# A change to a kernel

A Trainium2 kernel in Tile. Each change is traced through the code before it is run; then its result is given, and at the end why.

## The inputs

From the reference program:

~~~python
D_MODEL = 2048
BATCH = 1
SEQ = 512
DEPTH = 2
NORM_EPS = 1e-6
BLOCK = 128
LRU_WIDTH = 1024
LRU_BLOCKS = 8
LRU_BLOCK_DIM = LRU_WIDTH // LRU_BLOCKS
CONV_WIDTH = 4
LRU_C = 8.0
SWA_Q_HEADS = 16
SWA_KV_HEADS = 2
SWA_HEAD_DIM = 64
SWA_GROUP = SWA_Q_HEADS // SWA_KV_HEADS
SWA_WIDTH = SWA_Q_HEADS * SWA_HEAD_DIM
SWA_KV_WIDTH = SWA_KV_HEADS * SWA_HEAD_DIM
WINDOW = 128
EVEN_SPLITS = [LRU_WIDTH, LRU_WIDTH, SWA_WIDTH, SWA_KV_WIDTH, SWA_KV_WIDTH, SWA_WIDTH]
EVEN_IN = sum(EVEN_SPLITS)
EVEN_MIX = LRU_WIDTH + SWA_WIDTH
MLA_HEADS = 8
MLA_Q_RANK = 768
MLA_KV_RANK = 512
MLA_NOPE = 128
MLA_ROPE = 64
MLA_V = 128
MLA_WIDTH = MLA_HEADS * MLA_V
ROPE_THETA = 10000.0
DIFF_HEADS = 8
DIFF_QK = 64
DIFF_V = 2 * DIFF_QK
DIFF_QK_WIDTH = DIFF_HEADS * 2 * DIFF_QK
DIFF_WIDTH = DIFF_HEADS * DIFF_V
DIFF_LAYER_IDX = 1
DIFF_LAMBDA_INIT = 0.8 - 0.6 * math.exp(-0.3 * DIFF_LAYER_IDX)
ODD_IN = sum(ODD_SPLITS)
ODD_MIX = MLA_WIDTH + DIFF_WIDTH
~~~

The reference program's inputs, by name, type and shape:

~~~text
x: float32 [1, 512, 2048]
norm_gains: float32 [2, 2048]
final_norm_gain: float32 [2048]
l0_w_in: float32 [2048, 4352]
l0_conv_w: float32 [4, 1024]
l0_conv_b: float32 [1024]
l0_gate_x_w: float32 [8, 128, 128]
l0_gate_x_b: float32 [8, 128]
l0_gate_a_w: float32 [8, 128, 128]
l0_gate_a_b: float32 [8, 128]
l0_lru_lambda: float32 [1024]
l0_sinks: float32 [16]
l0_w_out: float32 [2048, 2048]
l1_w_in: float32 [2048, 6464]
l1_q_norm: float32 [768]
l1_w_uq: float32 [768, 1536]
l1_kv_norm: float32 [512]
l1_w_ukv: float32 [512, 2048]
l1_lambda_q1: float32 [64]
l1_lambda_k1: float32 [64]
l1_lambda_q2: float32 [64]
l1_lambda_k2: float32 [64]
l1_subln: float32 [128]
l1_w_out: float32 [2048, 2048]
~~~

## The kernel

This version passes the check below.

~~~python
import math
from contextlib import ExitStack
import numpy as np
import concourse.bass as bass
from concourse import mybir
from concourse._compat import with_exitstack
F32 = mybir.dt.float32
F32R = mybir.dt.float32r
AF = mybir.ActivationFunctionType
ALU = mybir.AluOpType
AX = mybir.AxisListType
P = 128
S = 512
D = 2048
KT = D // P
NB = S // P
EPS = 1e-6
NEG = -1e30
LAMBDA_INIT = 0.8 - 0.6 * math.exp(-0.3)
NSLOT = 76
DEBUG = False
MANUAL = {mybir.EngineType.PE, mybir.EngineType.Activation, mybir.EngineType.DVE}
C_G0, C_G1, C_GF = 0, 16, 32
C_CW = 48
C_CB = C_CW + 32
C_GXB = C_CB + 8
C_GAB = C_GXB + 8
C_LAM = C_GAB + 8
C_SINK = C_LAM + 8
C_QN = C_SINK + 16
C_KVN = C_QN + 6
C_SUB = C_KVN + 4
C_SGN = C_SUB + 1
C_DL = C_SGN + 1
NSM = C_DL + 256
class Interleave:
    def __init__(self):
        self.now = 0.0
        self.tasks = []
        self.n = 0
        self.busy = False
        self.forced = 0.0
        self.pace = 1.0
    def spawn(self, gen, delay=0.0):
        self.n += 1
        self.tasks.append((self.now + delay, self.n, gen))
    def _run(self, task):
        self.tasks.remove(task)
        try:
            d = next(task[2])
        except StopIteration:
            return
        self.tasks.append((self.now + d * self.pace, task[1], task[2]))
    def tick(self):
        if self.busy:
            return
        self.busy = True
        while True:
            ready = [t for t in self.tasks if t[0] <= self.now]
            if not ready:
                break
            self._run(min(ready, key=lambda t: t[:2]))
        self.busy = False
    def until(self, cond):
        while not cond():
            t = min(self.tasks, key=lambda t: t[:2])
            if t[0] > self.now:
                self.forced += t[0] - self.now
                self.now = t[0]
            self._run(t)
@with_exitstack
def trunk_kernel(ctx: ExitStack, tc, xT, w0, w0o, wg, w1, wuq, wuk, wuv, w1o, small, cst, outT):
    nc = tc.nc
    pe, act, dve, pool = nc.tensor, nc.scalar, nc.vector, nc.gpsimd
    cp = ctx.enter_context(tc.tile_pool(name="const", bufs=1))
    wp = ctx.enter_context(tc.tile_pool(name="wts", bufs=3))
    gp = ctx.enter_context(tc.tile_pool(name="gatew", bufs=2))
    bp = ctx.enter_context(tc.tile_pool(name="work", bufs=NSLOT))
    tp = ctx.enter_context(tc.tile_pool(name="tiny", bufs=24))
    ps = ctx.enter_context(tc.tile_pool(name="psum", bufs=2, space=bass.MemoryType.PSUM))
    E = mybir.EngineType
    if MANUAL:
        ctx.enter_context(tc.manual_schedule(engines=MANUAL))
    dp = ctx.enter_context(tc.tile_pool(name="scratch", bufs=1, space=bass.MemoryType.DRAM))
    il = Interleave()
    cnt = [0]
    def nm(s):
        cnt[0] += 1
        return f"{s}_{cnt[0]}"
    def wk(name, dt=F32):
        return bp.tile([P, S], dt, name=nm(name), tag="w")
    def tiny(n, name="t"):
        return tp.tile([P, n], F32, name=nm(name), tag="tiny")
    def bank(tag, name):
        return ps.tile([P, S], F32, name=nm(name), tag=tag, bufs=2)
    def mm(out, lhsT, rhs, start, stop):
        n = 1
        for d in rhs.shape[1:]:
            n *= d
        if rhs.dtype == F32R:
            il.now += n * 0.42e-3 if n >= 256 else 0.213
        else:
            il.now += n * 1.67e-3 + 0.005
        pe.matmul(out, lhsT, rhs, start=start, stop=stop, skip_group_check=True)
    def transpose(out, in_):
        il.now += 0.142
        pe.transpose(out, in_, ident)
    def high(dst, src):
        act.activation(dst, src, AF.Copy)
    def low(dst, src, h):
        dve.tensor_tensor(dst, src, h.bitcast(F32), ALU.subtract)
    def split(src, gain=None):
        h = wk("sh", F32R)
        l = wk("sl", F32R)
        if gain is None:
            high(h, src)
            low(l, src, h)
        else:
            act.activation(h, src, AF.Identity, scale=gain)
            dve.scalar_tensor_tensor(l, src, gain, h.bitcast(F32), ALU.mult, ALU.subtract)
        return h, l
    def mm3(out, wh, wl, x, start, stop):
        mm(out, wh, x[0], start, False)
        mm(out, wh, x[1], False, False)
        mm(out, wl, x[0], False, stop)
    pieces = []
    state = {"dma": 0, "split": 0}
    class Piece:
        def __init__(self, src, n, kept=False):
            self.src, self.n, self.kept = src, n, kept
            self.i = len(pieces)
            pieces.append(self)
        def load(self):
            self.raw = wp.tile([P, 1024], F32, name=nm("wr"), tag="wr")
            nc.sync.dma_start(self.raw[:, : self.n], self.src)
        def split(self):
            n = self.n
            if self.kept:
                self.parts = [split(self.raw[:, i : i + S]) for i in range(0, n, S)]
            else:
                h = wp.tile([P, 1024], F32R, name=nm("wh"), tag="wh")
                high(h[:, :n], self.raw[:, :n])
                l = wp.tile([P, 1024], F32R, name=nm("wl"), tag="wl")
                low(l[:, :n], self.raw[:, :n], h[:, :n])
                self.parts = [(h[:, i : i + S], l[:, i : i + S]) for i in range(0, n, S)]
            self.raw = None
        def ready(self):
            last = len(pieces) - 1
            while state["split"] <= min(self.i + 1, last):
                while state["dma"] <= min(state["split"] + 2, last):
                    pieces[state["dma"]].load()
                    state["dma"] += 1
                pieces[state["split"]].split()
                state["split"] += 1
        def get(self, off, n):
            h, l = self.parts[off // S]
            return h[:, off % S : off % S + n], l[:, off % S : off % S + n]
    jobs = []
    class Job:
        def __init__(self, parts, X, done, pre=None, norm=None, tag="mm", block=None, half=None):
            self.parts, self.X, self.done, self.pre, self.norm = parts, X, done, pre, norm
            self.tag, self.block, self.half = tag, block, half
            self.acc = None
            jobs.append(self)
        def step(self, j):
            pc, off, k = self.parts[j]
            pc.ready()
            il.until(lambda: self.X[k] is not None)
            x = self.X[k]
            out = self.acc
            start, stop = j == 0, j == len(self.parts) - 1
            if self.block is None:
                wh, wl = pc.get(off, P)
                if self.half is not None:
                    c = slice(256 * self.half, 256 * self.half + 256)
                    out, x = out[:, c], (x[0][:, c], x[1][:, c])
                mm3(out, wh, wl, x, start, stop)
            else:
                c = slice(self.block * P, (self.block + 1) * P)
                mm3(out, x[0][:, c], x[1][:, c], pc.get(off, S), start, stop)
            il.tick()
        def begin(self):
            if self.pre:
                self.pre()
            if self.acc is None:
                self.acc = bank(self.tag, "acc")
        def end(self):
            acc = self.acc
            if self.norm is None or self.norm.r is not None:
                self.done(acc)
            else:
                def wait():
                    while self.norm.r is None:
                        yield 0.5
                    self.done(acc)
                il.spawn(wait())
            il.tick()
        def run(self):
            self.begin()
            for j in range(len(self.parts)):
                self.step(j)
            self.end()
    def run_pair(a, b, n):
        m = len(a.parts) - n
        for j in (a, b):
            j.begin()
            for i in range(m):
                j.step(i)
        for j in (a, b):
            for i in range(m, m + n):
                j.step(i)
            j.end()
    def big_parts(wt, m, kept=False):
        parts = []
        for hf in range(2):
            pc = Piece(wt[m, hf], 1024, kept)
            parts += [(pc, j * P, hf * 8 + j) for j in range(8)]
        return parts
    def big_job(wt, m, X, done, pre=None, norm=None):
        return Job(big_parts(wt, m), X, done, pre, norm)
    def column_rstd(parts, n, rc, cols=None):
        cols = cols or range(NB)
        t = bank("pt", "rc")
        k = len(cols)
        for i, c in enumerate(cols):
            for j, s in enumerate(parts):
                mm(t[:, i : i + 1], s[:, c * P : (c + 1) * P], ones[:, 0:1], j == 0, j == len(parts) - 1)
        dve.tensor_scalar(rc, t[:, :k], 1.0 / n, EPS, ALU.mult, ALU.add)
        pool.tensor_tensor(rc, rc, nhalf[:, 0:1].to_broadcast([P, k]), ALU.pow)
    def broadcast(rc, k, out):
        rh = tp.tile([P, k], F32R, name=nm("rh"), tag="tinyr")
        rl = tp.tile([P, k], F32R, name=nm("rl"), tag="tinyr")
        dve.tensor_copy(rh, rc)
        low(rl, rc, rh)
        t = bank("pt", "rb")[:, : k * P]
        dgs = []
        for r in (rh, rl):
            dg = wk("dg", F32R)[:, : k * P]
            dve.tensor_tensor(dg.rearrange("p (b q) -> p b q", b=k),
                              ident.unsqueeze(1).to_broadcast([P, k, P]),
                              r.bitcast(F32).unsqueeze(2).to_broadcast([P, k, P]), ALU.mult)
            dgs.append(dg)
        yield 1.5
        mm(t, onesr, dgs[0], True, False)
        mm(t, onesr, dgs[1], False, True)
        out.append(t)
    class Norm:
        def __init__(self, n):
            self.acc, self.n, self.r = None, n, None
        def add(self, src):
            if self.acc is None:
                self.acc = wk("ss")
                act.activation(self.acc, src, AF.Square)
            else:
                sq = wk("sq")
                act.activation(sq, src, AF.Square)
                dve.tensor_tensor(self.acc, self.acc, sq, ALU.add)
        def finish(self):
            out = []
            self.col = cp.tile([P, NB], F32, name=nm("rcol"))
            column_rstd([self.acc], self.n, self.col)
            yield 2.0
            yield from broadcast(self.col, NB, out)
            yield 0.8
            r = wk("rstd")
            act.activation(r, out[0], AF.Copy)
            self.r = r
            self.acc = None
    sm = cp.tile([P, NSM], F32, name="sm")
    cc = cp.tile([P, 2 * P + 2 * P + S + 2 * S], F32, name="cc")
    ident = cc[:, 0:P]
    ones = cc[:, P : 2 * P]
    smask = cc[:, 2 * P : 4 * P]
    cmask = cc[:, 4 * P : 4 * P + S]
    cosT = cc[:, 4 * P + S : 4 * P + 2 * S]
    sinT = cc[:, 4 * P + 2 * S : 4 * P + 3 * S]
    nhalf = cp.tile([P, 1], F32, name="nhalf")
    pool.memset(nhalf, -0.5)
    onesr = cp.tile([P, P], F32R, name="onesr")
    g0 = cp.tile([P, KT], F32, name="g0")
    def col(c):
        return sm[:, c : c + 1]
    X0 = [None] * KT
    n0 = Norm(D)
    first = [bank("o", "acck"), bank("o", "accv")]
    W = {}
    def first_weights(m, q):
        raw = wk("fr")
        nc.sync.dma_start(raw, w0[m, q // 2][:, (q % 2) * S : (q % 2 + 1) * S])
        return raw
    pool.dma_start(g0, small[:, C_G0 : C_G0 + KT])
    xin = [None] * KT
    raws = {}
    def load_x(k):
        xin[k] = wk("xin")
        nc.sync.dma_start(xin[k], xT[k])
    raws[0, 0] = first_weights(0, 0)
    load_x(0)
    raws[1, 0] = first_weights(1, 0)
    for k in range(1, KT):
        if k % 4 == 3 and k < KT - 1:
            for m in range(2):
                raws[m, k // 4 + 1] = first_weights(m, k // 4 + 1)
        load_x(k)
    nc.sync.dma_start(sm, small)
    nc.sync.dma_start(cc, cst)
    def early(k):
        n0.add(xin[k])
        xin[k] = None
    for k in range(KT):
        if k % 4 == 0:
            W[0] = split(raws.pop((0, k // 4)))
        if k == 0:
            X0[k] = split(xin[k], g0[:, k : k + 1])
        if k % 4 == 0:
            W[1] = split(raws.pop((1, k // 4)))
        if k:
            X0[k] = split(xin[k], g0[:, k : k + 1])
        c = slice((k % 4) * P, (k % 4 + 1) * P)
        for m in range(2):
            mm3(first[m], W[m][0][:, c], W[m][1][:, c], X0[k], k == 0, k == KT - 1)
        if k >= 4 and k % 2 == 0:
            early(k // 2 - 2)
    W.clear()
    def first_norm():
        high(onesr, ones)
        for k in range(KT):
            if xin[k] is not None:
                n0.add(xin[k])
                xin[k] = None
                yield 0.75
        yield 1.0
        yield from keys_values()
    sp4 = cp.tile([P, 8], F32, name="sp4")
    nsink = cp.tile([P, 16], F32, name="nsink")
    lam = cp.tile([P, 1], F32, name="lam")
    subs = cp.tile([P, 1], F32, name="subs")
    def parameters():
        lam8 = sm[:, C_LAM : C_LAM + 8]
        na = tiny(8)
        dve.tensor_scalar(na, lam8, -1.0, None, ALU.mult)
        ab = tiny(8)
        dve.tensor_tensor(ab, na, lam8, ALU.max)
        ey = tiny(8)
        act.activation(ey, ab, AF.Exp, scale=-1.0)
        s1 = tiny(8)
        dve.tensor_scalar(s1, ey, 2.0, None, ALU.add)
        s2 = tiny(8)
        dve.reciprocal(s2, s1)
        sr = tiny(8)
        dve.tensor_tensor(sr, ey, s2, ALU.mult)
        sq2 = tiny(8)
        dve.tensor_tensor(sq2, sr, sr, ALU.mult)
        hp = tiny(8)
        dve.tensor_scalar(hp, sq2, 1.0 / 19.0, 1.0 / 17.0, ALU.mult, ALU.add)
        for j in (15, 13, 11, 9, 7, 5, 3, 1):
            dve.tensor_tensor(hp, hp, sq2, ALU.mult)
            dve.tensor_scalar(hp, hp, 1.0 / j, None, ALU.add)
        dve.tensor_tensor(hp, hp, sr, ALU.mult)
        relu = tiny(8)
        dve.tensor_scalar(relu, na, 0.0, None, ALU.max)
        dve.scalar_tensor_tensor(sp4, hp, 2.0, relu, ALU.mult, ALU.add)
        dve.tensor_scalar(sp4, sp4, 4.0, None, ALU.mult)
        dve.tensor_scalar(nsink, sm[:, C_SINK : C_SINK + 16], -1.0, None, ALU.mult)
        dl = cp.tile([P, 64], F32, name="dl")
        lame = []
        for j in range(2):
            acc = tiny(1)
            c = C_DL + 128 * j
            dve.tensor_tensor_reduce(dl, sm[:, c : c + 64], sm[:, c + 64 : c + 128], 1.0, 0.0, ALU.mult, ALU.add, acc)
            e = tiny(1)
            act.activation(e, acc, AF.Exp)
            lame.append(e)
        dve.scalar_tensor_tensor(lam, lame[0], LAMBDA_INIT, lame[1], ALU.add, ALU.subtract)
        dve.tensor_scalar(subs, col(C_SUB), 1.0 - LAMBDA_INIT, None, ALU.mult)
        yield 0
    def evac(acc, norm, name):
        assert norm.r is not None
        z = wk(name)
        dve.tensor_tensor(z, acc, norm.r, ALU.mult)
        return z
    def stacks(z):
        a, b = wk("qa", F32R), wk("qb", F32R)
        high(a[0:64], z[0:64])
        high(b[64:128], z[64:128])
        low(a[64:128], z[0:64], a[0:64])
        low(b[0:64], z[64:128], b[64:128])
        return a, b
    def stacked_scores(out, q, hh, qs, kh, kl, ks):
        r = slice(64 * hh, 64 * hh + 64)
        mm(out, q[:, qs], kh[:, ks], True, False)
        mm(out, q[r, qs], kl[r, ks], False, True)
    kh, kl, vs = [None] * 2, [None] * 2, [None] * 2
    def keys_values():
        yield from n0.finish()
        kz = evac(first[0], n0, "kz")
        vz = evac(first[1], n0, "vz")
        first.clear()
        yield 1.5
        t = bank("pt", "vt")
        for n in range(NB):
            transpose(t[:, n * P : (n + 1) * P], vz[:, n * P : (n + 1) * P])
        for g in range(2):
            r, q = slice(64 * g, 64 * g + 64), slice(64 - 64 * g, 128 - 64 * g)
            kh[g], kl[g] = wk("kh", F32R), wk("kl", F32R)
            high(kh[g][r], kz[r])
            high(kh[g][q], kz[r])
            low(kl[g][r], kz[r], kh[g][r])
            low(kl[g][q], kz[r], kh[g][r])
        yield 1.0
        t3 = t.rearrange("p (n f) -> p n f", n=NB)
        for g in range(2):
            v = wk("vs", F32R)
            v3 = v.rearrange("p (n f) -> p n f", n=NB)
            f = slice(64 * g, 64 * g + 64)
            high(v3[:, :, 0:64], t3[:, :, f])
            low(v3[:, :, 64:128], t3[:, :, f], v3[:, :, 0:64])
            vs[g] = v
    Y0 = [None] * 16
    hs, os_, zg = {}, {}, {}
    def lru(t, xp, gw):
        xc = wk("xc")
        cw = [col(C_CW + 8 * j + t) for j in range(4)]
        dve.tensor_scalar(xc, xp[:, 0:S], cw[0], col(C_CB + t), ALU.mult, ALU.add)
        for j in range(1, 4):
            dve.scalar_tensor_tensor(xc, xp[:, j : j + S], cw[j], xc, ALU.mult, ALU.add)
        yield 4.0
        gi, th = wk("gi"), wk("th")
        xs = split(xc)
        gh = gp.tile([P, 2 * P], F32R, name=nm("gh"), tag="gh", bufs=1)
        gl = gp.tile([P, 2 * P], F32R, name=nm("gl"), tag="gl", bufs=1)
        high(gh, gw)
        low(gl, gw, gh)
        yield 3.0
        for j, (dst, b) in enumerate(((gi, C_GXB), (th, C_GAB))):
            a = bank("sc", "ga")
            mm3(a, gh[:, j * P : (j + 1) * P], gl[:, j * P : (j + 1) * P], xs, True, True)
            act.activation(dst, a, AF.Sigmoid, bias=col(b + t))
        yield 2.0
        act.activation(th, th, AF.Tanh, scale=sp4[:, t : t + 1])
        dve.scalar_tensor_tensor(gi, gi, 2.0, xc, ALU.mult, ALU.mult)
        yield 1.0
        rec = wk("rec")
        dve.tensor_scalar(rec, th, 1.0, None, ALU.add)
        dve.reciprocal(rec, rec)
        sq = wk("sqt")
        act.activation(sq, th, AF.Sqrt)
        yield 3.0
        dve.tensor_tensor(sq, sq, rec, ALU.mult)
        dve.tensor_scalar(rec, rec, 2.0, -1.0, ALU.mult, ALU.add)
        dve.tensor_tensor(gi, gi, sq, ALU.mult)
        h = wk("h")
        dve.tensor_tensor_scan(h, rec, gi, 0.0, ALU.mult, ALU.add)
        hs[t] = h
    def swa(t, z):
        g = t // 4
        q = stacks(z)
        yield 3.5
        negm, den, prs = [], [], []
        for hh in range(2):
            negm.append(tiny(4, "negm"))
            den.append(tiny(4, "den"))
            prs.append([None, None])
        for half in range(2):
            for hh in range(2):
                hd = 2 * t + hh
                sc = bank("sc", "sc").rearrange("p (a b) -> p a b", a=2)
                pr = wk("pr").rearrange("p (a b) -> p a b", a=2)
                prs[hh][half] = pr
                for i in range(2):
                    n = 2 * half + i
                    k0 = max(n - 1, 0) * P
                    stacked_scores(sc[:, i], q[hh], hh, slice(n * P, (n + 1) * P), kh[g], kl[g], slice(k0, k0 + 2 * P))
                for i in range(2):
                    n = 2 * half + i
                    w, mk = (P, smask[:, P:]) if n == 0 else (2 * P, smask)
                    c = slice(n, n + 1)
                    dve.tensor_tensor_reduce(pr[:, i, :w], sc[:, i, :w], mk, -0.125, nsink[:, hd : hd + 1],
                                             ALU.add, ALU.min, negm[hh][:, c])
                    act.activation(pr[:, i, :w], pr[:, i, :w], AF.Exp, scale=-1.0,
                                   bias=negm[hh][:, c], accum_out=den[hh][:, c])
                yield 1.2
        for hh in range(2):
            es = tiny(4, "es")
            act.activation(es, negm[hh], AF.Exp, bias=col(C_SINK + 2 * t + hh))
            dve.tensor_tensor(den[hh], den[hh], es, ALU.add)
            dve.reciprocal(den[hh], den[hh])
            for n in range(NB):
                w = P if n == 0 else 2 * P
                pr = prs[hh][n // 2]
                dve.tensor_scalar(pr[:, n % 2, :w], pr[:, n % 2, :w], den[hh][:, n : n + 1], None, ALU.mult)
        yield 3.0
        def block(hh, n, cur):
            o = P if cur and n else 0
            return prs[hh][n // 2][:, n % 2, o : o + P]
        o0, o1 = bank("o", "o0"), bank("o", "o1")
        q0, q1 = (o.rearrange("p (h b q) -> p h b q", h=2, b=2) for o in (o0, o1))
        groups = [
            (0, [(0, 0, 1), (0, 1, 0), (1, 0, 1), (1, 1, 0)], [(o0, 0, S, True)]),
            (2, [(0, 2, 1), (0, 3, 0), (1, 2, 1), (1, 3, 0)], [(o1, 0, S, True)]),
            (1, [(0, 1, 1), (1, 1, 1), (0, 2, 0), (1, 2, 0)], [(q0[:, :, 1], 0, 256, False), (q1[:, :, 0], 256, 256, False)]),
            (3, [(0, 3, 1), (1, 3, 1)], [(q1[:, :, 1], 0, 256, False)]),
        ]
        pend = None
        def attend(j, ph, pl, outs):
            st = vs[g][:, j * P : (j + 1) * P]
            for o, c, n, first_ in outs:
                mm(o, st, ph[:, c : c + n], first_, False)
                mm(o, st, pl[:, c : c + n], False, True)
        for j, blks, outs in groups:
            pt = bank("pt", "pt")
            for i, b in enumerate(blks):
                transpose(pt[:, i * P : (i + 1) * P], block(*b))
            w = len(blks) * P
            ph, pl = wk("ph", F32R), wk("pl", F32R)
            high(ph[:, :w], pt[:, :w])
            low(pl[:, :w], pt[:, :w], ph[:, :w])
            yield 1.5
            if pend:
                attend(*pend)
            pend = (j, ph, pl, outs)
        yield 1.0
        attend(*pend)
        yield 1.0
        r = wk("so")
        A, B = slice(0, 64), slice(64, 128)
        for i, o in enumerate((o0, o1)):
            c = slice(256 * i, 256 * i + 256)
            act.activation(r[A, c], o[B, 0:256], AF.Copy)
            act.activation(r[B, c], o[A, 256:512], AF.Copy)
        yield 1.5
        for i, o in enumerate((o0, o1)):
            c = slice(256 * i, 256 * i + 256)
            dve.tensor_tensor(r[A, c], r[A, c], o[A, 0:256], ALU.add)
            dve.tensor_tensor(r[B, c], r[B, c], o[B, 256:512], ALU.add)
        os_[t] = r
    def gates0(t, za, zb):
        while t not in hs or t not in os_:
            yield 1.0
        act.activation(za, za, AF.Silu)
        act.activation(zb, zb, AF.Silu)
        yield 1.8
        dve.tensor_tensor(za, hs.pop(t), za, ALU.mult)
        dve.tensor_tensor(zb, os_.pop(t), zb, ALU.mult)
        Y0[2 * t] = za
        Y0[2 * t + 1] = zb
    def layer0_jobs(t):
        def x_done(acc):
            xp = gp.tile([P, S + 4], F32, name=nm("xp"), tag="xp", bufs=1)
            dve.memset(xp[:, 0:3], 0.0)
            dve.tensor_tensor(xp[:, 3 : 3 + S], acc, n0.r, ALU.mult)
            gw = gp.tile([P, 2 * P], F32, name=nm("gw"), tag="gw")
            pool.dma_start(gw, wg[t])
            il.spawn(lru(t, xp, gw), 0.5)
        def q_done(acc):
            il.spawn(swa(t, evac(acc, n0, "qz")), 1.0)
        zs = []
        def g_done(acc):
            zs.append(evac(acc, n0, "gz"))
            if len(zs) == 2:
                il.spawn(gates0(t, *zs), 1.0)
        big_job(w0, 2 + 4 * t, X0, x_done, None, n0)
        big_job(w0, 4 + 4 * t, X0, q_done, None, n0)
        big_job(w0, 3 + 4 * t, X0, g_done, None, n0)
        big_job(w0, 5 + 4 * t, X0, g_done, None, n0)
    il.spawn(first_norm())
    il.spawn(parameters(), 14.0)
    for t in range(8):
        layer0_jobs(t)
    class Output:
        def __init__(self, wt, Y, res, sink, count):
            self.Y, self.YS, self.res, self.xr = Y, [None] * 16, res, {}
            self.next = 0
            self.jobs = [big_job(wt, m, self.YS, self.done(m, sink), self.pre(m)) for m in range(count)]
        def split_next(self):
            k = self.next
            self.YS[k] = split(self.Y[k])
            self.Y[k] = None
            self.next += 1
        def splitter(self, upto, gap):
            while self.next < upto:
                while self.Y[self.next] is None:
                    yield 0.5
                self.split_next()
                yield gap
        def fetch(self, m):
            if m < 16 and m not in self.xr:
                self.xr[m] = wk("xr")
                pool.dma_start(self.xr[m], self.res[m])
        def pre(self, m):
            def f():
                if m == 0:
                    il.spawn(self.splitter(16, 0.65))
                self.fetch(m)
                self.fetch(m + 1)
            return f
        def done(self, m, sink):
            return lambda acc: sink(m, acc, self.xr.pop(m))
    x1d = dp.tile([16, P, S], F32, name="x1d")
    X1 = [None] * 16
    n1 = Norm(D)
    def sink0(m, acc, xr):
        dve.tensor_tensor(xr, acc, xr, ALU.add)
        pool.dma_start(x1d[m], xr)
        def post():
            X1[m] = split(xr, col(C_G1 + m))
            n1.add(xr)
            if m == 15:
                yield 1.5
                yield from n1.finish()
        il.spawn(post(), 0.8)
    O0 = Output(w0o, Y0, xT, sink0, 16)
    jobs[jobs.index(O0.jobs[0]) - 1].pre = lambda: il.spawn(O0.splitter(6, 1.3), 2.0)
    Y1 = [None] * 16
    def softmax_scores(sc, n, negm, sums, scale):
        nk = (n + 1) * P
        p = wk("p")
        dve.tensor_tensor_reduce(p[:, :nk], sc[:, :nk], cmask[:, S - nk :], -scale, 3e38, ALU.add, ALU.min, negm)
        act.activation(p[:, :nk], p[:, :nk], AF.Exp, scale=-1.0, bias=negm, accum_out=sums)
        return p
    def token_major(z, out):
        t = bank("pt", "vt")
        for n in range(NB):
            transpose(t[:, n * P : (n + 1) * P], z[:, n * P : (n + 1) * P])
        yield 0.8
        v = wk("v")
        act.activation(v, t, AF.Copy)
        out.append(v)
    def weighted(o, a, n, v):
        nk = (n + 1) * P
        pt = bank("pt", "pt")
        for b in range(n + 1):
            transpose(pt[:, b * P : (b + 1) * P], a[:, b * P : (b + 1) * P])
        aT = wk("aT")
        act.activation(aT[:, :nk], pt[:, :nk], AF.Copy)
        yield 1.5
        for b in range(n + 1):
            mm(o[:, n * P : (n + 1) * P], v[:, b * P : (b + 1) * P], aT[:, b * P : (b + 1) * P], b == 0, b == n)
    ods = {}
    junk = cp.tile([P, P], F32, name="junk")
    def diff(h, st):
        v = []
        yield from token_major(st["v"], v)
        v = v[0]
        yield 1.0
        q, kt, klow = st["q"], st["kh"], st["kl"]
        st.clear()
        o = bank("o", "do")
        ssq = tiny(NB, "ssq")
        def scores(n):
            nk = (n + 1) * P
            negm, sums, pp = tiny(2, "negm"), tiny(2, "sums"), []
            for c in range(2):
                sc = bank("sc", "sc")
                w = max(nk, 256)
                stacked_scores(sc[:, :w], q[c], c, slice(n * P, (n + 1) * P), kt[c], klow, slice(0, w))
                pp.append(softmax_scores(sc, n, negm[:, c : c + 1], sums[:, c : c + 1], 0.125))
            return pp, sums
        nxt = scores(0)
        yield 2.0
        for n in range(NB):
            (pp, sums), nk = nxt, (n + 1) * P
            if n < NB - 1:
                nxt = scores(n + 1)
            rr = tiny(2, "rr")
            dve.reciprocal(rr, sums)
            dve.tensor_tensor(rr[:, 1:2], rr[:, 1:2], lam, ALU.mult)
            dve.tensor_scalar(pp[1][:, :nk], pp[1][:, :nk], rr[:, 1:2], None, ALU.mult)
            dve.scalar_tensor_tensor(pp[0][:, :nk], pp[0][:, :nk], rr[:, 0:1], pp[1][:, :nk], ALU.mult, ALU.subtract)
            yield 3.0
            pt = bank("pt", "pt")
            for b in range(n + 1):
                transpose(pt[:, b * P : (b + 1) * P], pp[0][:, b * P : (b + 1) * P])
            aT = wk("aT")
            act.activation(aT[:, :nk], pt[:, :nk], AF.Copy)
            yield 1.5
            on = o[:, n * P : (n + 1) * P]
            for b in range(n + 1):
                mm(on, aT[:, b * P : (b + 1) * P], v[:, b * P : (b + 1) * P], b == 0, b == n)
            act.activation(junk, on, AF.Square, accum_out=ssq[:, n : n + 1])
        yield 1.0
        dve.tensor_scalar(ssq, ssq, 1.0 / P, EPS, ALU.mult, ALU.add)
        pool.tensor_tensor(ssq, ssq, nhalf[:, 0:1].to_broadcast([P, NB]), ALU.pow)
        yield 1.5
        osb = wk("osb")
        for n in range(NB):
            c = slice(n * P, (n + 1) * P)
            dve.tensor_scalar(osb[:, c], o[:, c], ssq[:, n : n + 1], None, ALU.mult)
        ods[h] = osb
    def diff_gate(h, z):
        while h not in ods:
            yield 1.0
        act.activation(z, z, AF.Silu)
        osb = ods.pop(h)
        t = bank("pt", "ot")
        for n in range(NB):
            transpose(t[:, n * P : (n + 1) * P], osb[:, n * P : (n + 1) * P])
        yield 1.2
        dve.scalar_tensor_tensor(z, z, subs, t, ALU.mult, ALU.mult)
        Y1[h] = z
    def diff_jobs(h):
        st = {}
        def q_done(acc):
            z = evac(acc, n1, "dq")
            def f():
                st["q"] = stacks(z)
                yield 0
            il.spawn(f(), 1.0)
        def k_done(acc):
            z = evac(acc, n1, "dk")
            def f():
                lo = wk("kl", F32R)
                a = [wk("kh", F32R), wk("kh", F32R)]
                for c in range(2):
                    r, s = slice(64 * c, 64 * c + 64), slice(64 - 64 * c, 128 - 64 * c)
                    high(a[c][r], z[r])
                    high(a[c][s], z[r])
                    low(lo[r], z[r], a[c][r])
                st["kh"], st["kl"] = a, lo
                yield 0
            il.spawn(f(), 1.0)
        def v_done(acc):
            st["v"] = evac(acc, n1, "dv")
            il.spawn(diff(h, st), 1.5)
        def g_done(acc):
            il.spawn(diff_gate(h, evac(acc, n1, "dg")), 1.0)
        big_job(w1, 4 * h, X1, q_done, None, n1)
        big_job(w1, 4 * h + 1, X1, k_done, None, n1)
        big_job(w1, 4 * h + 2, X1, v_done, None, n1)
        big_job(w1, 4 * h + 3, X1, g_done, None, n1)
    for h in range(8):
        diff_jobs(h)
    MG = [None] * 8
    def mla_gate_job(h):
        def done(acc):
            z = evac(acc, n1, "mg")
            def f():
                act.activation(z, z, AF.Silu)
                MG[h] = z
                yield 0
            il.spawn(f(), 1.0)
        big_job(w1, 32 + h, X1, done, None, n1)
    class Latent:
        def __init__(self, base, n, gcol):
            self.C, self.norm, self.n = [None] * n, Norm(n * P), n
            for j in range(n):
                big_job(w1, base + j, X1, self.done(j, gcol), None, n1)
        def done(self, j, gcol):
            def f(acc):
                z = evac(acc, n1, "cz")
                def g():
                    self.C[j] = split(z, col(gcol + j))
                    self.norm.add(z)
                    if j == self.n - 1:
                        yield 1.5
                        yield from self.norm.finish()
                    else:
                        yield 0
                il.spawn(g(), 1.0)
            return f
    KR = []
    def rope_key_done(acc):
        z = evac(acc, n1, "kr")
        def f():
            zs = wk("krs")
            for a, b in ((0, 32), (32, 0), (64, 96), (96, 64)):
                act.activation(zs[a : a + 32], z[b : b + 32], AF.Copy)
            yield 2.5
            dve.scalar_tensor_tensor(zs, zs, col(C_SGN), sinT, ALU.mult, ALU.mult)
            dve.tensor_tensor(z, z, cosT, ALU.mult)
            dve.tensor_tensor(z, z, zs, ALU.add)
            yield 1.5
            KR.extend(split(z))
        il.spawn(f(), 1.0)
    for h in range(5):
        mla_gate_job(h)
    LQ = Latent(45, 6, C_QN)
    LKV = Latent(41, 4, C_KVN)
    big_job(w1, 40, X1, rope_key_done, None, n1)
    for h in range(5, 8):
        mla_gate_job(h)
    qrs = {}
    VC = {}
    def value_jobs(g):
        pcs = [Piece(wuv[g, i], 1024) for i in range(2)]
        def done(n):
            def f(acc):
                v = wk("v")
                act.activation(v, acc, AF.Identity, scale=LKV.norm.col[:, n : n + 1])
                VC[g, n] = v
            return f
        for n in range(NB):
            Job([(pcs[k // 2], (k % 2) * S, k) for k in range(4)], LKV.C, done(n), None, LKV.norm, block=n)
    def rope_jobs(g):
        ab = []
        def done(acc):
            ab.append(evac(acc, LQ.norm, "ur"))
            if len(ab) == 2:
                il.spawn(f(*ab), 1.0)
        def f(a, b):
            ra, rb, t1, t2 = wk("ra"), wk("rb"), wk("rt"), wk("rt")
            dve.tensor_tensor(ra, a, cosT, ALU.mult)
            dve.tensor_tensor(t1, b, sinT, ALU.mult)
            dve.tensor_tensor(ra, ra, t1, ALU.subtract)
            yield 0.5
            dve.tensor_tensor(rb, b, cosT, ALU.mult)
            dve.tensor_tensor(t2, a, sinT, ALU.mult)
            dve.tensor_tensor(rb, rb, t2, ALU.add)
            for i in range(2):
                yield 1.0
                z = wk("qr")
                for j in range(2):
                    r = 32 * (2 * i + j)
                    act.activation(z[64 * j : 64 * j + 32], ra[r : r + 32], AF.Copy)
                    act.activation(z[64 * j + 32 : 64 * j + 64], rb[r : r + 32], AF.Copy)
                yield 3.0
                s = stacks(z)
                qrs[4 * g + 2 * i], qrs[4 * g + 2 * i + 1] = s
        for i in range(2):
            pc = Piece(wuq[8 + 2 * g + i][:, :768], 768)
            Job([(pc, j * P, j) for j in range(6)], LQ.C, done, None, LQ.norm)
    core = [0]
    def mla(h, st):
        while h not in qrs or not KR or "q" not in st or "k" not in st or h > core[0] + 1:
            yield 0.5
        q, k, qr = st["q"], st["k"], qrs.pop(h)
        st.clear()
        hh = h % 2
        r = slice(64 * hh, 64 * hh + 64)
        vc = slice((h % 4) * P, (h % 4 + 1) * P)
        v = [VC[h // 4, n] for n in range(NB)]
        if h % 4 == 3:
            for n in range(NB):
                del VC[h // 4, n]
        o = bank("o", "mo")
        def scores(n):
            w = max((n + 1) * P, 256)
            qs = slice(n * P, (n + 1) * P)
            sc = bank("sc", "sc")
            out = sc[:, :w]
            mm3(out, q[0][:, qs], q[1][:, qs], (k[0][:, :w], k[1][:, :w]), True, False)
            mm(out, qr[:, qs], KR[0][:, :w], False, False)
            mm(out, qr[r, qs], KR[1][r, :w], False, True)
            sums = tiny(1, "sums")
            return softmax_scores(sc, n, tiny(1, "negm"), sums, 192.0 ** -0.5), sums
        nxt = scores(0)
        yield 2.0
        for n in range(NB):
            (p, sums), nk = nxt, (n + 1) * P
            if n < NB - 1:
                nxt = scores(n + 1)
            dve.reciprocal(sums, sums)
            dve.tensor_scalar(p[:, :nk], p[:, :nk], sums, None, ALU.mult)
            yield 2.0
            pt = bank("pt", "pt")
            for b in range(n + 1):
                transpose(pt[:, b * P : (b + 1) * P], p[:, b * P : (b + 1) * P])
            aT = wk("aT")
            act.activation(aT[:, :nk], pt[:, :nk], AF.Copy)
            yield 1.5
            for b in range(n + 1):
                mm(o[:, n * P : (n + 1) * P], v[b][:, vc], aT[:, b * P : (b + 1) * P], b == 0, b == n)
        core[0] += 1
        yield 0.8
        dve.tensor_tensor(MG[h], o, MG[h], ALU.mult)
        Y1[8 + h] = MG[h]
    def mla_jobs(h, pk):
        st = {}
        def q_done(acc):
            z = evac(acc, LQ.norm, "qn")
            def f():
                st["q"] = split(z)
                yield 0
            il.spawn(f(), 1.0)
        def k_done(acc):
            z = evac(acc, LKV.norm, "kn")
            def f():
                st["k"] = split(z)
                yield 0
            il.spawn(f(), 1.0)
            il.spawn(mla(h, st), 2.5)
        pc = Piece(wuq[h][:, :768], 768)
        Job([(pc, j * P, j) for j in range(6)], LQ.C, q_done, None, LQ.norm)
        Job([(pk, (h % 2) * S + j * P, j) for j in range(4)], LKV.C, k_done, None, LKV.norm)
    for h in range(8):
        if h % 4 == 0:
            rope_jobs(h // 4)
            value_jobs(h // 4)
        if h % 2 == 0:
            pk = Piece(wuk[h // 2], 1024)
        mla_jobs(h, pk)
    X2 = [None] * 16
    n2 = Norm(D)
    TAIL = 3
    outs = {}
    def sink1(m, acc, xr):
        dve.tensor_tensor(xr, acc, xr, ALU.add)
        X2[m] = xr
        def post():
            n2.add(xr)
            yield 0
        il.spawn(post(), 0.8)
    O1 = Output(w1o, Y1, x1d, sink1, 16 - TAIL)
    def finish(half, parts):
        c = slice(256 * half, 256 * half + 256)
        rc = cp.tile([P, 2], F32, name=nm("rcf"))
        column_rstd(parts, D, rc, [2 * half, 2 * half + 1])
        yield 2.0
        out = []
        yield from broadcast(rc, 2, out)
        yield 0.5
        for m0, n in ((0, 4), (4, 4), (8, 4), (12, 2), (14, 2)):
            st = wp.tile([P, 1024], F32, name=nm("st"), tag="wr").rearrange("p (m t) -> p m t", m=4)
            for m in range(m0, m0 + n):
                dve.scalar_tensor_tensor(st[:, m - m0], X2[m][:, c], col(C_GF + m), out[0], ALU.mult, ALU.mult)
                yield 0.4
            nc.sync.dma_start(outT[m0 : m0 + n].rearrange("m p t -> p m t")[:, :, c], st[:, :n])
    def tail_done(m, half):
        c = slice(256 * half, 256 * half + 256)
        def f(acc):
            if half == 0:
                X2[m] = O1.xr.pop(m)
            x = X2[m][:, c]
            dve.tensor_tensor(x, acc[:, c], x, ALU.add)
            def post():
                sq = wk("sq")
                act.activation(sq[:, c], x, AF.Square)
                if m < 15:
                    dve.tensor_tensor(n2.acc[:, c], n2.acc[:, c], sq[:, c], ALU.add)
                    yield 0
                else:
                    yield 0.5
                    yield from finish(half, [n2.acc, sq])
            il.spawn(post(), 0.4)
        return f
    tails = []
    for i, m in enumerate(range(16 - TAIL, 16)):
        tails.append((m, big_parts(w1o, m, m < 15), "mm" if i < 2 else "o"))
    for half in range(2):
        for i, (m, parts, tag) in enumerate(tails):
            pre = (lambda m: (lambda: (O1.fetch(m), O1.fetch(m + 1))))(m) if half == 0 else None
            j = Job(parts, O1.YS, tail_done(m, half), pre, tag=tag, half=half)
            if half == 0:
                outs[m] = j
            else:
                def share(m=m, j=j):
                    j.acc = outs[m].acc
                j.pre = share
    skip = None
    for i, j in enumerate(jobs):
        if j is O1.jobs[0]:
            run_pair(j, jobs[i + 1], 3)
            skip = jobs[i + 1]
        elif j is not skip:
            j.run()
    il.until(lambda: not il.tasks)
    if DEBUG:
        print("forced", il.forced, "clock", il.now)
def _ranges(*spans):
    return np.concatenate([np.arange(a, b) for a, b in spans])
def _tiles0():
    q, k, v, g = 2048, 3072, 3200, 3328
    out = [_ranges((k, k + 128)), _ranges((v, v + 128))]
    for t in range(8):
        out.append(_ranges((t * 128, t * 128 + 128)))
        out.append(_ranges((1024 + t * 128, 1024 + t * 128 + 128)))
        out.append(_ranges((q + t * 128, q + t * 128 + 128)))
        out.append(_ranges((g + t * 128, g + t * 128 + 128)))
    return out
def _tiles1():
    cq, ckv, kr, mg, dq, dk, dv, dg = 0, 768, 1280, 1344, 2368, 3392, 4416, 5440
    out = []
    for h in range(8):
        for b in (dq, dk, dv, dg):
            out.append(_ranges((b + 128 * h, b + 128 * h + 128)))
    for h in range(8):
        out.append(_ranges((mg + 128 * h, mg + 128 * h + 128)))
    out.append(_ranges((kr, kr + 64), (kr, kr + 64)))
    for j in range(4):
        out.append(_ranges((ckv + 128 * j, ckv + 128 * j + 128)))
    for j in range(6):
        out.append(_ranges((cq + 128 * j, cq + 128 * j + 128)))
    return out
def _pack(w, tiles, rows=None):
    if rows is not None:
        w = w[rows]
    out = np.empty((len(tiles), w.shape[0] // 1024, 128, 1024), w.dtype)
    for i, c in enumerate(tiles):
        p = w[:, c].reshape(-1, 8, 128, 128).transpose(0, 2, 1, 3)
        out[i] = p.reshape(p.shape[0], 128, 1024)
    return out
def _pack_small(w, cols):
    p = w[:, cols].reshape(-1, 128, len(cols)).transpose(1, 0, 2)
    return p.reshape(128, -1)
def _constants():
    i = np.arange(128)
    ident = np.eye(128, dtype=np.float32)
    ones = np.ones((128, 128), np.float32)
    rel = i[:, None] + 128 - np.arange(256)[None, :]
    smask = np.where((rel >= 0) & (rel < 128), np.float32(0), np.float32(NEG))
    cmask = np.zeros((128, 512), np.float32)
    cmask[:, 384:] = np.where(i[None, :] <= i[:, None], np.float32(0), np.float32(NEG))
    freq = np.float32(10000.0) ** (-np.arange(32, dtype=np.float32) / np.float32(32))
    ang = freq[:, None] * np.arange(512, dtype=np.float32)[None, :]
    cos = np.tile(np.cos(ang.astype(np.float64)).astype(np.float32), (4, 1))
    sin = np.tile(np.sin(ang.astype(np.float64)).astype(np.float32), (4, 1))
    sgn = np.tile(np.repeat(np.array([-1, 1], np.float32), 32), 2)
    return np.ascontiguousarray(np.concatenate([ident, ones, smask, cmask, cos, sin], 1)), sgn
def kernel(x, norm_gains, final_norm_gain,
           l0_w_in, l0_conv_w, l0_conv_b, l0_gate_x_w, l0_gate_x_b, l0_gate_a_w, l0_gate_a_b,
           l0_lru_lambda, l0_sinks, l0_w_out,
           l1_w_in, l1_q_norm, l1_w_uq, l1_kv_norm, l1_w_ukv,
           l1_lambda_q1, l1_lambda_k1, l1_lambda_q2, l1_lambda_k2, l1_subln, l1_w_out):
    import concourse.bacc as _bacc
    import concourse.tile as _tile
    from concourse.bass_utils import run_bass_kernel_spmd as _run
    A = np.asarray
    x = A(x)
    xT = np.ascontiguousarray(x[0].T).reshape(16, 128, 512)
    plain = [np.arange(128 * m, 128 * m + 128) for m in range(16)]
    w0 = _pack(A(l0_w_in), _tiles0())
    rows0 = np.concatenate([_ranges((128 * t, 128 * t + 128), (1024 + 128 * t, 1152 + 128 * t)) for t in range(8)])
    w0o = _pack(A(l0_w_out), plain, rows0)
    wg = np.ascontiguousarray(np.concatenate([A(l0_gate_x_w), A(l0_gate_a_w)], axis=2))
    w1 = _pack(A(l1_w_in), _tiles1())
    rows1 = np.concatenate([np.arange(1024, 2048), np.arange(1024)])
    w1o = _pack(A(l1_w_out), plain, rows1)
    uq = A(l1_w_uq)
    wuq = np.zeros((12, 128, 1024), uq.dtype)
    for h in range(8):
        wuq[h, :, :768] = _pack_small(uq, np.arange(192 * h, 192 * h + 128))
    for g in range(2):
        for i in range(2):
            cols = _ranges(*[(192 * h + 128 + 32 * i, 192 * h + 160 + 32 * i) for h in range(4 * g, 4 * g + 4)])
            wuq[8 + 2 * g + i, :, :768] = _pack_small(uq, cols)
    ukv = A(l1_w_ukv)
    wuk = np.stack([
        np.concatenate([_pack_small(ukv, np.arange(256 * h, 256 * h + 128)) for h in (2 * i, 2 * i + 1)], 1)
        for i in range(4)])
    wuv = np.stack([
        _pack_small(ukv, _ranges(*[(256 * h + 128, 256 * h + 256) for h in range(4 * g, 4 * g + 4)]))
        .reshape(128, 2, 1024).transpose(1, 0, 2) for g in range(2)])
    cst, sgn = _constants()
    def cols(v):
        return A(v).reshape(-1, 128).T
    def rep(v):
        return np.broadcast_to(A(v)[None, :], (128, A(v).shape[0]))
    small = np.ascontiguousarray(np.concatenate([
        cols(A(norm_gains)[0]), cols(A(norm_gains)[1]), cols(final_norm_gain),
        *[cols(A(l0_conv_w)[j]) for j in range(4)], cols(l0_conv_b),
        A(l0_gate_x_b).T, A(l0_gate_a_b).T, cols(l0_lru_lambda), rep(l0_sinks),
        cols(l1_q_norm), cols(l1_kv_norm), cols(l1_subln), sgn[:, None],
        rep(l1_lambda_q1), rep(l1_lambda_k1), rep(l1_lambda_q2), rep(l1_lambda_k2)], axis=1))
    arrays = {"xT": xT, "w0": w0, "w0o": w0o, "wg": wg, "w1": w1, "wuq": wuq, "wuk": wuk, "wuv": wuv, "w1o": w1o,
              "small": small, "cst": cst}
    arrays = {k: np.ascontiguousarray(v) for k, v in arrays.items()}
    nc = _bacc.Bacc("TRN2", target_bir_lowering=False, num_devices=1)
    args = [nc.dram_tensor("in_" + k, v.shape, mybir.dt.from_np(v.dtype), kind="ExternalInput").ap()
            for k, v in arrays.items()]
    out = nc.dram_tensor("outT", (16, 128, 512), F32, kind="ExternalOutput").ap()
    with _tile.TileContext(nc) as tc:
        trunk_kernel(tc, *args, out)
    r = _run(nc, [{"in_" + k: v for k, v in arrays.items()}], core_ids=[0])
    o = r.results[0]["outT"].reshape(2048, 512)
    return np.ascontiguousarray(o.T).reshape(1, 512, 2048)
~~~

## The check

Each version is built for the chip and then run in the instruction-level simulator with its race detector on. The run must end, and the outputs must be finite and agree with the reference within bounds. A version can fail by a data race, a semaphore race, a deadlock, NaN or inf, wrong values, a read of memory that it has not written, or a refusal by the build. The simulator fills memory that was never written with NaN and refuses most reads of bytes that still belong to an earlier tile. Tile gives a tile its slot at its first write; tiles of one tag take their slots in the order in which the code first writes them, while other ready work may be reordered; a deadlock over slots is found when the kernel is built.

## Change 1, to the kernel above

~~~diff
--- before.py
+++ after.py
@@ -19,6 +19,11 @@
 LAMBDA_INIT = 0.8 - 0.6 * math.exp(-0.3)
 NSLOT = 76
 DEBUG = False
+AHEAD = 2
+PRE = 8
+SWAY = 2.0
+O1GAP = 2.0
+O1HEAD = 5
 MANUAL = {mybir.EngineType.PE, mybir.EngineType.Activation, mybir.EngineType.DVE}
 C_G0, C_G1, C_GF = 0, 16, 32
 C_CW = 48
@@ -146,7 +151,7 @@
             self.raw = None
         def ready(self):
             last = len(pieces) - 1
-            while state["split"] <= min(self.i + 1, last):
+            while state["split"] <= min(self.i + AHEAD, last):
                 while state["dma"] <= min(state["split"] + 2, last):
                     pieces[state["dma"]].load()
                     state["dma"] += 1
@@ -210,14 +215,14 @@
             for i in range(m, m + n):
                 j.step(i)
             j.end()
-    def big_parts(wt, m, kept=False):
+    def big_parts(wt, m, kept=(False, False)):
         parts = []
         for hf in range(2):
-            pc = Piece(wt[m, hf], 1024, kept)
+            pc = Piece(wt[m, hf], 1024, kept[hf])
             parts += [(pc, j * P, hf * 8 + j) for j in range(8)]
         return parts
-    def big_job(wt, m, X, done, pre=None, norm=None):
-        return Job(big_parts(wt, m), X, done, pre, norm)
+    def big_job(wt, m, X, done, pre=None, norm=None, kept=(False, False)):
+        return Job(big_parts(wt, m, kept), X, done, pre, norm)
     def column_rstd(parts, n, rc, cols=None):
         cols = cols or range(NB)
         t = bank("pt", "rc")
@@ -479,7 +484,7 @@
                                              ALU.add, ALU.min, negm[hh][:, c])
                     act.activation(pr[:, i, :w], pr[:, i, :w], AF.Exp, scale=-1.0,
                                    bias=negm[hh][:, c], accum_out=den[hh][:, c])
-                yield 1.2
+                yield SWAY
         for hh in range(2):
             es = tiny(4, "es")
             act.activation(es, negm[hh], AF.Exp, bias=col(C_SINK + 2 * t + hh))
@@ -568,10 +573,11 @@
     for t in range(8):
         layer0_jobs(t)
     class Output:
-        def __init__(self, wt, Y, res, sink, count):
+        def __init__(self, wt, Y, res, sink, count, held=0):
             self.Y, self.YS, self.res, self.xr = Y, [None] * 16, res, {}
             self.next = 0
-            self.jobs = [big_job(wt, m, self.YS, self.done(m, sink), self.pre(m)) for m in range(count)]
+            self.jobs = [big_job(wt, m, self.YS, self.done(m, sink), self.pre(m), None, (False, m < held))
+                         for m in range(count)]
         def split_next(self):
             k = self.next
             self.YS[k] = split(self.Y[k])
@@ -587,10 +593,10 @@
             if m < 16 and m not in self.xr:
                 self.xr[m] = wk("xr")
                 pool.dma_start(self.xr[m], self.res[m])
-        def pre(self, m):
+        def pre(self, m, gap=0.65):
             def f():
-                if m == 0:
-                    il.spawn(self.splitter(16, 0.65))
+                if m == 0 and self.res is xT:
+                    il.spawn(self.splitter(16, gap))
                 self.fetch(m)
                 self.fetch(m + 1)
             return f
@@ -610,7 +616,7 @@
                 yield from n1.finish()
         il.spawn(post(), 0.8)
     O0 = Output(w0o, Y0, xT, sink0, 16)
-    jobs[jobs.index(O0.jobs[0]) - 1].pre = lambda: il.spawn(O0.splitter(6, 1.3), 2.0)
+    jobs[jobs.index(O0.jobs[0]) - 1].pre = lambda: il.spawn(O0.splitter(PRE, 0.9), 1.0)
     Y1 = [None] * 16
     def softmax_scores(sc, n, negm, sums, scale):
         nk = (n + 1) * P
@@ -782,7 +788,7 @@
     qrs = {}
     VC = {}
     def value_jobs(g):
-        pcs = [Piece(wuv[g, i], 1024) for i in range(2)]
+        pcs = [Piece(wuv[g, i], 1024, True) for i in range(2)]
         def done(n):
             def f(acc):
                 v = wk("v")
@@ -882,12 +888,14 @@
         pc = Piece(wuq[h][:, :768], 768)
         Job([(pc, j * P, j) for j in range(6)], LQ.C, q_done, None, LQ.norm)
         Job([(pk, (h % 2) * S + j * P, j) for j in range(4)], LKV.C, k_done, None, LKV.norm)
+    heads = []
     for h in range(8):
         if h % 4 == 0:
             rope_jobs(h // 4)
             value_jobs(h // 4)
         if h % 2 == 0:
             pk = Piece(wuk[h // 2], 1024)
+        heads.append(len(jobs))
         mla_jobs(h, pk)
     X2 = [None] * 16
     n2 = Norm(D)
@@ -900,7 +908,7 @@
             n2.add(xr)
             yield 0
         il.spawn(post(), 0.8)
-    O1 = Output(w1o, Y1, x1d, sink1, 16 - TAIL)
+    O1 = Output(w1o, Y1, x1d, sink1, 16 - TAIL, 2)
     def finish(half, parts):
         c = slice(256 * half, 256 * half + 256)
         rc = cp.tile([P, 2], F32, name=nm("rcf"))
@@ -933,9 +941,10 @@
                     yield from finish(half, [n2.acc, sq])
             il.spawn(post(), 0.4)
         return f
+    jobs[heads[O1HEAD]].pre = lambda: il.spawn(O1.splitter(16, O1GAP))
     tails = []
     for i, m in enumerate(range(16 - TAIL, 16)):
-        tails.append((m, big_parts(w1o, m, m < 15), "mm" if i < 2 else "o"))
+        tails.append((m, big_parts(w1o, m, (m < 15, m < 15)), "mm" if i < 2 else "o"))
     for half in range(2):
         for i, (m, parts, tag) in enumerate(tails):
             pre = (lambda m: (lambda: (O1.fetch(m), O1.fetch(m + 1))))(m) if half == 0 else None
~~~

### Trace

1. The hunks, in order.
 - Constants: AHEAD=2, PRE=8, SWAY=2.0, O1GAP=2.0, O1HEAD=5.
 - `ready` splits pieces up to `self.i + AHEAD`, formerly `+ 1`. This touches tags "wr", "wh" and "wl", in pool "wts" with bufs=3.
 - `big_parts` and `big_job` take `kept` as a pair, one flag per half piece.
 - `swa` yields 2.0 where it yielded 1.2: interleave timing only.
 - `Output` gains `held`. The second half piece of each job m < held is kept, so it goes to tag "w" instead of "wh"/"wl".
 - `pre` spawns its splitter only when `self.res is xT`.
 - O0's early splitter goes to 8 entries with gap 0.9 and delay 1.0.
 - `value_jobs` pieces become kept (tag "w").
 - `heads` records the job index of each head, and O1 gets held=2.
 - `jobs[heads[5]].pre` spawns O1's splitter.
 - The tails pass a pair to `big_parts`.

2. New names and call shapes. `big_parts(w1o, m, (m < 15, m < 15))` supplies the pair that `kept[hf]` indexes, and the default is a pair too. `Piece(wuv[g, i], 1024, True)` calls the class directly, so a scalar is right there. In `big_job(..., self.pre(m), None, (False, m < held))` the order is pre, norm, kept, which matches the signature. `heads[5]` is `len(jobs)` before `mla_jobs(5)`, hence q(5), whose `pre` was None. All of this closes.

3. Who splits O1's inputs? O1.res is `x1d`, so `pre(0)` spawns nothing there. The only splitter comes from q(5)'s `pre`. It waits while `self.Y[self.next] is None`, and `il.until(lambda: self.X[k] is not None)` drives it forward if a job needs an entry sooner. Every YS entry has a writer. For O0, `res is xT` holds, so two splitters run, as before; each checks `self.next` and shares the counter. One detail: both can wait in the inner loop on the same k, and after one advances, the other re-reads `self.Y[self.next]`. Its test uses the current `next`, and `split_next` follows at once. The exception is the end, where `next` could reach 16 while the other is still inside the inner loop. The early one stops at 8, so only an overshoot by the early one is possible, and that only splits one entry sooner. No fault.

4. Ordinary big jobs under AHEAD=2. At the first step on piece i, piece i+2 is split. Live "wh" tiles are i, i+1 and i+2, three of three. The slot it takes is that of i-1, whose last matmul is already ahead on PE. Raw loads still run to `state["split"] + 2`, three "wr" tiles. Sequential use fits exactly, with no slack left.

5. v0 and v1 are read alternately by four jobs, and by step v1 two further pieces would be split. They are now kept, so they hold tag "w" tiles and do not count against "wh". That closes this place.

6. Another shared piece: `pk = Piece(wuk[h // 2], 1024)` is not kept and is read by k(h) and k(h+1). Number the pieces of group 0: r0=0, r1=1, v0=2, v1=3, pk0=4, wq0=5, wq1=6, pk1=7, wq2=8. Jobs run as rope, value x4, q(0) on 5, k(0) on 4, q(1) on 6, k(1) on 4.
 - Before the change: q(0) splits up to 6, so pk0, wq0 and wq1 are live. q(1) splits 7, and wq0 is dead by then, so pk1 takes its slot. Three live at most.
 - After: step v0 splits 4 and step v1 splits 5. q(0) step 0 splits 6 and then 7. pk0, wq0 and wq1 are all still to be read, so pk1 is a fourth live tile of a three-slot tag. Its `high(h[:, :n], ...)` on ScalarE must wait for the last matmul of q(0), which frees wq0.

7. Is the wait in q(0) already a cycle? It is one if PE, before the end of q(0), needs ScalarE work issued after that `high`. q(0) reads wq0 and LQ.C, both split earlier. Its "mm" bank was evacuated by a value `done` issued earlier. By then the tasks of `diff` have run out (about 24 units of delay, against some eighteen big jobs of about 10 each), and rope's `f` issues no PE work. No cycle is forced here: ScalarE stalls until q(0) ends, then goes on.

8. q(1): step 0 on piece 6 splits up to 8. The slots hold pk0 (still read by k(1)), wq1 (being read by q(1)) and pk1 (read by k(2) and k(3)). wq2 is again a fourth live tile. The first slot that can come free is wq1's, after q(1)'s last matmul. So `high` of wq2 stands on ScalarE waiting for the end of q(1). Does PE need later ScalarE work inside q(1)?

9. Clock by hand. Let k(0) end at T. Its `k_done` runs `il.spawn(f(), 1.0)` and `il.spawn(mla(h, st), 2.5)`. q(1) step 0 calls `pc.ready()` at T, so wq2's `high` is issued first. Each step is three matmuls of 512 columns, 3 x 0.215 = 0.645.
 - After step 1: T+1.29. `f` runs `st["k"] = split(z)`, a ScalarE `high` behind the stalled one, and a DVE `low` behind wq2's `low`.
 - After step 3: T+2.58. `mla(0)` is due. Its conditions: KR was filled three gate jobs ago. qrs[0] came about 5.5 units after the rope jobs, while the value jobs alone take 10.3. "q" was set during k(0) and "k" at T+1.29, and `0 > core[0] + 1` is false. So it runs `scores(0)`, whose `mm3(out, q[0]..., (k[0]..., k[1]...))` goes onto PE.
 - q(1) steps 4 and 5 follow those matmuls on PE. Even a retry 0.5 later would land after step 4, still ahead of step 5.

10. The cycle is therefore: scores(0) on PE waits for k(0)'s split on ScalarE; that split stands behind wq2's `high`; the `high` waits for wq1's slot; the slot waits for q(1) steps 4 and 5, behind scores(0) on PE. The Trainium skill's PSUM page states that the ScalarE and VectorE queues are strict FIFO and that matmuls start and complete in program order, so nothing in hardware steps past. MANUAL lists PE, Activation and DVE under `manual_schedule`. Its implementation is not printed, but its name and the Interleave class mean that code order is kept on these engines.

11. Remaining places. The pairs of heads 2/3, 4/5 and 6/7 repeat the pattern with other tasks in flight. Kept value and O1 pieces add 4 "w" tiles each to a 76-slot tag. That pressure is not needed for the finding and cannot be totalled here.

12. Weighing: no unwritten read and no wrong index was found. Tile waits for the slot instead of overwriting, so wrong values are not expected. The fault met first is a slot cycle on "wh" around head 1, since `pk` stays in a three-slot tag while AHEAD=2 makes a fourth tile live. The forecast is a deadlock found at build; the remaining doubt is whether the scheduler may move ScalarE work past the stalled `high`.

Verdict before the run: it deadlocks (chance of passing: 11 in 100).

### Result

The version deadlocked.

~~~text
DeadlockException: Deadlock detected!
Tile wr_1857_9904 (needed by I-9905, InstDMACopy from kernel.py::140) is waiting for a slot of tag 'wr' of pool 'wts' (bufs=3); all of that tag's slots are held by wr_1823_9771, wr_1826_9777, wr_1837_9829.
Tile wh_1838_9831 (needed by I-9832, InstActivation from kernel.py::114) is waiting for a slot of tag 'wh' of pool 'wts' (bufs=3); all of that tag's slots are held by wh_1802_9675, wh_1824_9773, wh_1827_9779.
If the tiles on a line above must be live at the same time, raise bufs= for their tag or give some of them another tag.
  line 1070, in kernel: with _tile.TileContext(nc) as tc:
~~~

## Trying a fix

Steps 8 to 10 hold: wh_1838 is wq2's split, issued at q(1); wh_1802, wh_1824 and wh_1827 are pk0, wq1 and pk1. wr_1857 waits because wr_1823 is wq2's raw tile. The 768-wide pieces straddling a shared pk need lookahead one; keeping pk would load tag "w".

~~~diff
--- before.py
+++ after.py
@@ -152,5 +152,6 @@
         def ready(self):
             last = len(pieces) - 1
-            while state["split"] <= min(self.i + AHEAD, last):
+            ahead = AHEAD if self.n == 1024 else 1
+            while state["split"] <= min(self.i + ahead, last):
                 while state["dma"] <= min(state["split"] + 2, last):
                     pieces[state["dma"]].load()
~~~

With the patch q(0) stops at wq1, and q(1) stops at pk1, so pk0, wq1 and pk1 fill three slots; the later pairs likewise hold at most three. All 1024-wide pieces keep lookahead two, and O1's first pair has its second halves kept. The patch adds no tile. The remaining risk is tag "w" with 76 slots, where kept value pieces meet both value groups; a hand total there comes near 73. Chance of passing: 73 in 100.

The patched version passed the check.

The pass bears out the cause; the total near 73 is not measured, and the patched version was not run on a chip. It cures the cycle by giving up the second piece of lookahead on all 768-wide pieces, the rope pieces included, where no shared piece required it.

## Why change 1 failed

The rule, from the code and the build's message: tiles of a tag that are live together must fit its `bufs`, or the read that frees a slot must not wait on the stalled write or on work that is kept behind it, here by `manual_schedule`. The first kernel shared `pk` too, but `self.i + 1` kept three tiles live. The patched version restores that distance at the 768-wide pieces and cures the fault for the check.

On a chip. The build stops while the instructions are being ordered, so no program exists and nothing reaches a chip.

The trace in hindsight. Steps 6 to 10 decided it, and they hold on the slot count and the cycle. Step 9's "about 5.5 units" omits the wait for ticks: 6.45, still inside the 10.3 of the value jobs. Step 10 rested on unprinted `manual_schedule`; the message fits its reading. Step 11 left the "w" tiles untotalled; the patched version passes with the same kept value and O1 pieces, which settles them for this check. Step 4 argued only sequential use and left `run_pair` unchecked. Only O1's first two jobs go through `run_pair`, and their second halves are kept by held=2, so no fourth "wh" tile is live there. O0's jobs run one after another, and step 4's count covers them.

To carry over. When a prefetch distance over a fixed-slot tag grows, list the tiles live at each piece that is read again after later pieces have begun. If they exceed bufs, follow whether the freeing read waits on the stalled write or on work that is kept behind it, as `manual_schedule` does here.
